# A change to a kernel

A Trainium2 kernel in raw Bass. Each change is traced through the code before it is run; then its result is given, and at the end why.

## The inputs

From the reference program:

~~~python
D_MODEL = 1024
BATCH = 1
SEQ = 256
DEPTH = 2
A_HEADS = 4
A_HEAD_DIM = 128
D_A = A_HEADS * A_HEAD_DIM
CHUNK = 128
B_GROUPS = 4
D_B = D_MODEL - D_A
B_CONV = 3
D_IN_AB = 2 * D_A + 3 * D_B
D_RNN = D_MODEL
LRU_HEADS = 8
LRU_HEAD_DIM = D_RNN // LRU_HEADS
C_CONV = 4
LRU_C = 8.0
N_GROUPS = 4
EXPERTS_PER_GROUP = 8
N_EXPERTS = N_GROUPS * EXPERTS_PER_GROUP
TOP_K = 2
D_EXPERT = 512
MOE_BLOCK = 128
N_EVEN = (DEPTH + 1) // 2
N_ODD = DEPTH // 2
EPS = 1e-6
POOL_WINDOWS = (2, 4, 8, 16)
POOL_GROUPS = len(POOL_WINDOWS)
POOL_GROUP_DIM = D_MODEL // 8
POOL_DIM = POOL_GROUPS * POOL_GROUP_DIM
POOL_WMAX = max(POOL_WINDOWS)
HEAD_DIM = 64
N_Q_HEADS = D_MODEL // 128
N_KV_HEADS = 2
GQA_GROUP = N_Q_HEADS // N_KV_HEADS
ATTN_DIM = N_Q_HEADS * HEAD_DIM
KV_DIM = N_KV_HEADS * HEAD_DIM
WINDOW = 128
BLOCK = 128
ROPE_THETA = 500000.0
ROT_DIM = HEAD_DIM // 4
N_BRANCHES = 2
IN_DIM = POOL_DIM + ATTN_DIM + 2 * KV_DIM + N_BRANCHES * D_MODEL
D_FF = 2816
def setup_inputs(seed=0):
    out = dict(first_inputs(seed))
    for name, value in second_inputs(seed + 1).items():
        if name != "x":
            out[name + "_2"] = value
    return out
def setup_inputs(seed=0):
    import zlib
    import numpy as np
    out = dict(_drawn_inputs(seed))
    spreads = {}
    factors = {'c_b_a': 8.0,
     'c_b_x': 5.849,
     'moe_b_rg': 4.089,
     'q_norm_2': 8.0,
     'k_norm_2': 8.0,
     'sinks_2': 46.118}
    for name, (base, spread) in spreads.items():
        noise = np.random.default_rng([zlib.crc32(name.encode()), seed]).standard_normal(out[name].shape)
        drawn = base * np.exp(spread * noise) if base else spread * noise
        out[name] = __import__('jax').numpy.asarray(drawn.astype(out[name].dtype))
    for name, factor in factors.items():
        out[name] = (out[name] * factor).astype(out[name].dtype)
    return out
~~~

## The kernel

This version passes the check below. Parts that the changes do not touch are left out, as marked.

~~~python
import numpy as np
import concourse.bass as bass
from concourse import mybir
from concourse.alu_op_type import AluOpType as ALU
F32 = mybir.dt.float32
I32 = mybir.dt.int32
BF16 = mybir.dt.bfloat16
F32R = mybir.dt.float32r
ACTF = mybir.ActivationFunctionType
X = mybir.AxisListType.X
P = 128
D = 1024
KD = D // P
T = 256
# ... lines 15 to 18 left out
N_GROUPS, PER_GROUP = 4, 8
N_EXP = N_GROUPS * PER_GROUP
D_EXP = 512
FE = D_EXP // P
CAP = 32
QUAD = P // CAP
QUADS = N_EXP // QUAD
# ... lines 26 to 31 stand in the diff
WINDOWS = (2, 4, 8, 16)
EDGE = max(WINDOWS)
ROT = HD // 4
HALF_ROT = ROT // 2
NEG = -1e30
RING = 6
CHUNK = 256
RING_F = KD * CHUNK
EXP_F = KD * D_EXP
WORK_F = 8912
SCRATCH_F = 10080
def constant_table():
    i = np.arange(P)
    parts = [("ident", np.eye(P)), ("ones", np.ones((P, P))), ("mean", np.full((P, P), 1.0 / D))]
    parts.append(("causal", (i[None, :] <= i[:, None]) * 1.0))
    parts.append(("before", (i[:, None] < i[None, :]) * 1.0))
    parts.append(("eps", np.full((P, 1), EPS)))
    parts.append(("iota", np.tile(np.arange(CAP, dtype=np.float64), (P, 1))))
    parts.append(("rank", np.tile(PER_GROUP - np.arange(PER_GROUP), (P, 1))))
# ... lines 51 to 56 left out
    parts.append(("rcount", np.tile(cnt.reshape(1, -1), (P, 1))))
# ... lines 58 to 64 left out
    return where, np.concatenate([v for _, v in parts], axis=1).astype(np.float32)
def small_layout():
    cols = [("norm_mix_g", 2 * KD), ("norm_ffn_g", 2 * KD), ("norm_final_g", KD),
# ... lines 68 to 73 left out
    for name, n in cols:
        where[name] = (at, n)
        at += n
    return where, at
def dense_chunks():
    def cols(n, l, c0, w=CHUNK):
        return lambda f: of_rows(f(n, l)[:, c0:c0 + w])
    def of_rows(w):
# ... lines 82 to 89 stand in the diff
        return lambda f: f(n, l)[:, c0:c0 + 512].reshape(2, 4, HD, 512).swapaxes(1, 2).reshape(P, -1)
    chunks = []
    chunks += [(("ab", j), wide("ab_w_in", 0, 2 * CHUNK, j), j > 0) for j in range(2)]
    chunks += [(("ab", 2 + j), cols("ab_w_in", 0, c * CHUNK), True) for j, c in enumerate((0, 1, 6, 7, 8, 9, 4, 5))]
    chunks += [(("ab", 10 + c), cols("ab_w_out", 0, c * CHUNK), True) for c in range(4)]
    chunks += [(("lru", c), cols("c_w_in", 0, (4 + c) * CHUNK), c > 0) for c in range(4)]
# ... lines 96 to 109 stand in the diff
            chunks += [((s, 2 + j), cols("w_in_2", l, c * CHUNK), True) for j, c in enumerate([4, 0, 1] + list(range(5, 13)))]
            chunks.append(((s, "pool_w"), heads_of("pool_w_2", l), False))
            chunks += [((s, "wp", c), cols("w_pool_branch_2", l, c * 512, 512), True) for c in range(2)]
            chunks += [((s, "wa", c), attn_rows("w_attn_branch_2", l, c * 512), True) for c in range(2)]
            chunks += [((s, 13 + c), cols("w_out_2", l, c * CHUNK), True) for c in range(4)]
    return chunks
# ... lines 116 to 119 left out
    def up(self, *event):
        self.n += self.step
        self.at[event] = self.n
        return self.sem
# ... lines 124 to 128 left out
    def wait_ge(self, signal, *event):
        value = signal.value(event)
        if self.seen.get(signal.name, 0) < value:
            self.seen[signal.name] = value
            self.e.wait_ge(signal.sem, value)
def build(nc, a, out, known):
    G, V, S, TE = nc.gpsimd, nc.vector, nc.scalar, nc.tensor
    PE, ACT, DVE, POOL, SP = (Waiting(e) for e in (nc.tensor, nc.scalar, nc.vector, nc.gpsimd, nc.sync))
    mm = nc.tensor.matmul
# ... lines 138 to 142 left out
    products = signal("products")
    rounded = signal("rounded")
    acted = signal("acted")
    remainder = signal("remainder")
    vec = signal("vec")
# ... lines 148 to 158 left out
    cw, _ = constant_table()
# ... lines 160 to 163 left out
    def place(name, n, dt=F32, at=None):
        if at is None:
            at = top[0]
            top[0] += (4 * n + 63) // 64 * 64
        return nc.alloc_sbuf_tensor_at(name, [P, n], dt, offset=at)[:, :], at
    def k_view(ap, n):
        return ap.rearrange("p (k n) -> p k n", n=n)
    consts, consts_at = place("consts", n_const)
    small, _ = place("small", n_small)
    xflat, _ = place("xT", KD * T)
    hflat, h_at = place("hT", KD * T)
    xT, hT = k_view(xflat, T), k_view(hflat, T)
    work, work_at = place("work", WORK_F)
    rinv, _ = place("rinv", T + 8)
    root_inverse, rinv, of_token = rinv, rinv[:, 0:T], rinv[:, T:T + TT]
    both = [place(n, KD)[0] for n in ("gain_both", "gain_squared")]
    most_tokens, _ = place("most_tokens", 2, I32)
    zeros, _ = place("zeros", 256, F32)
    zeros = nc.alloc_sbuf_tensor_at("zeros16", [P, 512], BF16, offset=_)[:, :]
    rank_of = nc.alloc_sbuf_tensor_at("rank_of16", [P, 2 * P], BF16, offset=consts_at + 4 * cw["causal"][0])[:, :]
    before16, ones16 = rank_of[:, 0:P], rank_of[:, P:2 * P]
    probe, _ = place("probe", 1)
    n_route = KD * (N_GROUPS + N_EXP)
    routers, _ = place("routers", 2 * n_route)
    w_route = [k_view(routers[:, l * n_route:(l + 1) * n_route], N_GROUPS + N_EXP) for l in range(2)]
    dense, dense_at = place("dense_ring", RING * RING_F)
    dense_ring = [dense[:, s * RING_F:(s + 1) * RING_F] for s in range(RING)]
    ring3, ring3_at = place("expert_ring_a", 3 * EXP_F)
    lent, lent_at = place("expert_ring_b", 3 * EXP_F)
    spare_place, spare_at = place("spare_place", EXP_F)
    assert top[0] <= nc.sbuf_top
    expert_ring = [m[:, s * EXP_F:(s + 1) * EXP_F] for m in (ring3, lent) for s in range(3)]
    extra = [dense[:, s * EXP_F:(s + 1) * EXP_F] for s in range(3)]
    further_places = [work[:, 0:EXP_F], spare_place]
    w_halves = [[place(f"w_{h}{i}", RING_F, F32R, where + 4 * j * RING_F)[0] for j, h in enumerate(("hi", "lo"))]
                for i, where in enumerate((lent_at, lent_at + 8 * RING_F, spare_at))]
# ... lines 200 to 207 stand in the diff
    again_done = {(l, tag): (nc.alloc_semaphore(f"pe_{tag}{l}"), nc.alloc_semaphore(f"act_{tag}{l}"),
                             nc.alloc_semaphore(f"dve_{tag}{l}"),
                             [nc.alloc_semaphore(f"matrix{s}_{tag}{l}") for s in range(RING)],
                             nc.alloc_semaphore(f"shift_{tag}{l}"))
                  for l in range(2) for tag in ("more", "rest")}
    turns = nc.alloc_semaphore("turns")
# ... lines 214 to 237 left out
    silu_g, hidT, hid = ([wk(2 * P) for _ in range(2)] for _ in range(3))
# ... lines 239 to 252 left out
    def rows(m):
        return m.rearrange("p a (r j) -> p (a r) j", j=PER_GROUP)
# ... lines 255 to 263 left out
    hid_f = [work[:, (2 + i) * GF * T:(3 + i) * GF * T] for i in range(2)]
# ... lines 265 to 295 left out
    chunks = dense_chunks()
# ... lines 297 to 300 left out
    halves_of = {key: n % 2 for n, key in enumerate(early)} | {key: n % 3 for n, key in enumerate(halved[len(early):])}
    held_by, held_before = {}, {}
    for key in halved:
# ... lines 304 to 312 left out
        return key[1] in ("d", "wp", "wa") or key[0] in AS_COLUMNS and key[1] in (0, 1)
# ... lines 314 to 322 left out
    STAGES = ["ab", "moe0", "lru", "moe1", "f10", "m0", "f20", "f11", "m1", "f21"]
# ... lines 324 to 326 left out
    before = dict(zip(STAGES, ["in"] + STAGES))
# ... lines 328 to 335 left out
    def after_of(s):
        return STAGES[STAGES.index(s) + 1] if s != STAGES[-1] else None
# ... lines 338 to 349 left out
    def seq(ins, *event):
        ins.then_inc(vec.up(*event), 1)
        DVE.e.wait_ge(vec.sem, vec.n)
        DVE.seen[vec.name] = vec.n
# ... lines 354 to 356 left out
    def pair(ap, q):
        return ap[:, 2 * q:2 * q + 2, :]
    whole_h = view(work, 0, KD)
    def two(b):
        return b.rearrange("p (f t) -> p f t", f=2)
# ... lines 362 to 364 left out
    LAST_PAIR = 2 * QUADS - 1
    FIRST_XS_BANK = (0, 1, 6, 7)
    def places(l):
# ... lines 368 to 379 left out
        last, after = {}, []
# ... lines 381 to 385 left out
    def number_of(pr, s):
        first = (LAST_PAIR - 1) * RING
# ... lines 388 to 391 left out
    def numbered(n):
        first = (LAST_PAIR - 1) * RING
# ... lines 394 to 411 left out
    def pe_program(_):
        emptied = [()] * 8
        def claim(b, *by):
            if emptied[b]:
                PE.wait_ge(*emptied[b])
            emptied[b] = by
# ... lines 418 to 422 left out
        def triple(o, w, x, start, stop, **kw):
            mm(o, w[0], x[0], start=start, stop=False, **kw)
            mm(o, w[0], x[1], start=False, stop=False, **kw)
            return mm(o, w[1], x[0], start=False, stop=stop, **kw)
# ... lines 427 to 440 left out
        def tile_products(key, b, ready, x=h_halves, ks=range(KD), between=None):
            w = weights(key)
            for f in range(2):
                if f and between:
                    between()
                PE.wait_ge(remainder, key, f)
# ... lines 447 to 451 left out
        def rows_in_steps(key, b, ready, steps, x=h_halves, said=None):
# ... lines 453 to 464 left out
        def split_products(key, b, s, between=None):
# ... lines 466 to 477 left out
        def split_by_rows(key, b, s):
# ... lines 479 to 485 left out
            for f in range(2):
                PE.wait_ge(remainder, key, f)
                for k in range(KD):
                    ins = mm(bank[b + f][:, 0:T], w[1][:, f, k, :], h_halves[0][:, k, :], start=False, stop=k == KD - 1,
                             skip_group_check=True)
# ... lines 491 to 513 left out
        def project(s, first, ready, ks=range(KD), x=h_halves, steps=((0, 1, 2, 3, 4, 5), (6, 7))):
            after = after_of(s)
# ... lines 516 to 661 left out
        def moe(l):
# ... lines 663 to 678 left out
            mm(b7[:, 2 * N_EXP:3 * N_EXP], ones16, chosen[:, 1, :], start=False, stop=True).then_inc(
# ... lines 680 to 695 left out
        def gate_up(pr, m, matrix, ks=range(KD)):
# ... lines 697 to 706 left out
        def down(pr, x, f, w, b, cols, parts):
            c = (f % 2) * P + x * 2 * CAP + (f // 2) * CAP
            r0 = (2 * pr + x) * CAP
            w = w.rearrange("p (q f n) -> p q f n", f=FE, n=CHUNK)
            return mm(bank[b][r0:r0 + CAP, cols], hidT[pr][:, c:c + CAP], w[:, parts, f, :], start=f == 0, stop=f == FE - 1)
# ... lines 712 to 726 left out
        def gates_of(l, pair, m):
            matrix = []
            for x in range(2):
                where, event = matrix_event(l, pair, 2 * m + x)
                PE.wait_ge(event, l, pair, 2 * m + x)
# ... lines 732 to 769 left out
        def quad(l, qd):
# ... lines 771 to 781 left out
            for pr in range(2):
# ... lines 783 to 786 left out
                PE.wait_ge(vec, "hid", l, qd, pr)
                claim(4, vec, "hidT", l, qd, pr)
                transposes(4, hid[pr]).then_inc(products.up("hidT", l, qd, pr), 1)
# ... lines 790 to 802 left out
                down_pair(pr, matrix).then_inc(products.up("down", l, 2 * qd + pr), 1)
# ... lines 804 to 813 left out
        def last_downs(l):
            matrix = [matrix_event(l, LAST_PAIR - 1 + pr, 4 + x)[0] for pr in range(2) for x in range(2)]
            for q in range(4):
# ... lines 817 to 822 left out
                ins.then_inc(products.up("down", l, LAST_PAIR, *((q,) if q < 3 else ())), 1)
# ... lines 824 to 838 left out
        def further(l, tag, passes):
            fp, fa, fv, fm, _ = again_done[l, tag]
            with TE.Fori(0, passes) as p:
                with TE.Fori(0, QUADS) as g:
# ... lines 843 to 849 left out
                    for pr in range(2):
# ... lines 851 to 855 left out
                        transposes(4, hid[pr]).then_inc(fp, 1)
# ... lines 857 to 860 left out
                    for q, b in enumerate((5, 0, 1, 4)):
# ... lines 862 to 864 left out
        def ffn(s):
            def gate_up_of(g):
                mean_in = ("g", 1) if s == "f10" else None
                for kind, b in GLU_BANK.items():
                    key = (s, kind[0], g)
                    for f in range(2):
                        claim(b + f, *((acted, "part") if key in AS_LOADED else (vec, "joined")), s, kind, g)
                    if key in AS_LOADED:
                        first_products(s, b)
                    else:
                        if (kind, g) == ("gate", 0):
                            split_by_rows(key, b, s)
                            continue
# ... lines 878 to 908 stand in the diff
                b = 1 + j if j < 3 else 6 + j % 2
                if j < 2:
                    if j == 0:
                        claim(1, acted, "qkv", s, 0)
                        claim(2, acted, "qkv", s, 1)
# ... lines 914 to 916 left out
                elif j == 2:
# ... lines 918 to 953 left out
            PE.wait_ge(remainder, "poolY", s, 3)
# ... lines 955 to 983 left out
            PE.wait_ge(remainder, "oT", s, 1)
# ... lines 985 to 987 left out
        def branch(s, br, i):
# ... lines 989 to 991 left out
            PE.wait_ge(remainder, key, 1)
            w = [k_view(m, 512) for m in w_halves[halves_of[key]]]
            b = BRANCH_BANK[br][i]
            claim(b, vec, "merge", s, br, i)
            for f in range(2):
                for k in range(4):
                    ins = triple(bank[b][:, f * T:(f + 1) * T], [v[:, k, (2 * q + f) * P:(2 * q + f + 1) * P] for v in w],
# ... lines 999 to 1004 left out
                lru()
        for l in range(2):
            ffn(f"f1{l}")
            mix(l)
            ffn(f"f2{l}")
# ... lines 1010 to 1017 stand in the diff
    def act_program(_):
        probes = [0]
        def table(function):
            if probes[0]:
                ACT.wait_ge(acted, "probe", probes[0])
            probes[0] += 1
            S.activation(probe[:, :], zeros[:, 0:2].bitcast(F32), function).then_inc(acted.up("probe", probes[0]), 1)
        def hi(key, halves=(0, 1)):
            ACT.wait_ge(dense_loaded[place_of[key]], *key)
            for f in halves:
                if held_before[key]:
                    ACT.wait_ge(products, *used(held_before[key], f))
                if key[0] in ("lru", "f10"):
                    where = ("b", halves_of[key]) if halves_of[key] < 2 else ("w", 1)
                    ACT.wait_ge(products, *last_of(0 if key[0] == "lru" else 1, *where))
                S.copy(half_of(key, f, 0), tile_of(slot(key), key, f)).then_inc(rounded.up(key, f), 1)
        def square_for_tokens(s, q):
# ... lines 1035 to 1037 left out
            S.activation(pair(squares_of_moe, q), pair(xT, q), ACTF.Square).then_inc(acted.up("sq", s, q), 1)
        def gained(s, q):
            ACT.wait_ge(*x_event(s, q))
            if s == "lru":
                ACT.wait_ge(products, *last_of(0, "b", 2))
            elif s == "f10":
                ACT.wait_ge(products, *last_of(1, "b", 2))
                ACT.wait_ge(vec, "gain_both")
            elif halves_free[s]:
                ACT.wait_ge(products, *halves_free[s])
            for k in (2 * q, 2 * q + 1):
                S.activation(h_halves[0][:, k, :], xT[:, k, :], ACTF.Copy, scale=GAIN[s][:, k:k + 1]).then_inc(
                    rounded.up("h", s, k), 1)
        def whole(s, ks=range(KD)):
            for k in ks:
# ... lines 1053 to 1055 left out
                S.activation(whole_h[:, k, :], xT[:, k, :], ACTF.Copy, scale=GAIN[s][:, k:k + 1]).then_inc(
                    acted.up("whole", s, k), 1)
        def squares(s):
# ... lines 1059 to 1062 left out
            for q in range(4):
                S.activation(pair(hT, q), pair(xT, q), ACTF.Square).then_inc(acted.up("sq", s, q), 1)
# ... lines 1065 to 1068 left out
        def ab():
# ... lines 1070 to 1085 left out
            for j in range(2):
                hi(("ab", 4 + j))
                ACT.wait_ge(vec, "us", j)
                S.activation(pair(ab_y, j), pair(ab_y, j), ACTF.Gelu_apprx_tanh).then_inc(acted.up("u", j), 1)
            ACT.wait_ge(products, "wsT")
            S.copy(wsT.rearrange("p h t -> p (h t)"), bank[2]).then_inc(acted.up("wsT"), 1)
# ... lines 1092 to 1102 left out
            for q in (0, 2, 1, 3):
                ACT.wait_ge(products, ("ab", 9), *(("rows", q) if q < 3 else (1,)))
                ACT.wait_ge(vec, *(("yb", q - 2) if q > 1 else ("ya", 2 * q + 1)))
                S.copy(pair(h_halves[0], q), pair(ab_y, q)).then_inc(rounded.up("y", q), 1)
            hi(("ab", 11))
            project("ab", 10, [("ab", 12), ("ab", 13)])
        def project(s, first, ahead):
            after = after_of(s)
# ... lines 1111 to 1118 left out
        def lru():
# ... lines 1120 to 1134 left out
            def gates(g):
# ... lines 1136 to 1144 left out
                for h in (2 * g, 2 * g + 1):
                    less = lru_cst[:, 1, h:h + 1]
                    ins = S.activation(hT[:, h, :], lru_ra[:, h, :], ACTF.Tanh, bias=less, scale=less)
                ins.then_inc(acted.up("less", g), 1)
                ACT.wait_ge(acted, "less", g)
# ... lines 1150 to 1166 left out
            for g in range(4):
                ACT.wait_ge(vec, "factor", g)
                S.activation(pair(hT, g), pair(hT, g), ACTF.Sqrt).then_inc(acted.up("root", g), 1)
            for j in range(4):
                ACT.wait_ge(vec, "scaled_gate", j)
                S.activation(pair(lru_gate, j), pair(lru_gate, j), ACTF.Gelu_apprx_tanh).then_inc(acted.up("gelu", j), 1)
            hi(("lru", 10))
            hi(("lru", 11))
            for g in range(4):
                ACT.wait_ge(vec, "gy", g)
                ACT.wait_ge(products, ("lru", 7), 1)
                S.copy(pair(h_halves[0], g), pair(lru_gate, g)).then_inc(rounded.up("gy", g), 1)
# ... lines 1179 to 1208 left out
        def quad(l, qd):
            if qd:
                ACT.wait_ge(products, "gather", l, qd, 0)
                ACT.wait_ge(products, "gu", l, 2 * qd - 1, 1)
                S.copy(xs[:, 0:4, :].rearrange("p k c -> p (k c)"), bank[0]).then_inc(acted.up("xs", l, qd), 1)
            else:
                for i, b in enumerate(FIRST_XS_BANK):
                    ACT.wait_ge(products, "gather", l, 0, i)
                    S.copy(xs[:, 2 * i:2 * i + 2, :].rearrange("p k c -> p (k c)"), bank[b][:, 0:2 * P]).then_inc(
# ... lines 1218 to 1221 left out
            S.copy(spread, bank[5][:, 0:T]).then_inc(acted.up("spread", l, qd), 1)
            for pr in range(2):
                ACT.wait_ge(products, "gu", l, 2 * qd + pr, 1)
                if qd:
                    ACT.wait_ge(vec, "hid", l, qd - 1, pr)
# ... lines 1227 to 1229 left out
            if qd == QUADS - 1:
                for q in range(4):
                    ACT.wait_ge(products, "down", l, LAST_PAIR, *((q,) if q < 3 else ()))
                    S.copy(y_slots[:, q * CHUNK:(q + 1) * CHUNK], bank[LAST_Y_BANK[q]][:, 0:CHUNK]).then_inc(
                        acted.up("y", l, qd, q), 1)
                return
            ACT.wait_ge(products, "down", l, 2 * qd + 1)
            S.copy(y_slots[:, 0:512], bank[6]).then_inc(acted.up("y", l, qd), 1)
# ... lines 1238 to 1243 left out
        def further(l, tag, passes):
            fp, fa, fv, _, _ = again_done[l, tag]
            with S.Fori(0, passes) as p:
                with S.Fori(0, QUADS) as g:
                    it = p * QUADS + g
                    S.wait_ge(fp, it * 10 + 1)
                    S.copy(xs[:, 0:4, :].rearrange("p k c -> p (k c)"), bank[0]).then_inc(fa, 1)
                    S.wait_ge(fp, it * 10 + 3)
                    S.copy(spread, bank[5][:, 0:T]).then_inc(fa, 1)
# ... lines 1253 to 1256 left out
                    S.copy(y_slots[:, 0:512], bank[6]).then_inc(fa, 1)
                    S.wait_ge(fv, it * 14 + 14)
        def ffn(s):
            if s == "f10":
                whole(s)
            hi((s, "u", 0))
            if s == "f10":
                for q in range(4):
                    gained(s, q)
                squares(s)
            def part(kind, n):
                b = GLU_BANK[kind]
                ACT.wait_ge(products, (s, kind[0], n), 1)
                if (s, kind, n) == ("f10", "gate", 0):
                    ins = S.copy(silu_f[0], bank[b])
                else:
                    if n > (s == "f10" and kind == "gate"):
                        ACT.wait_ge(vec, "joined", s, kind, n - 1)
                    ins = S.copy(two(part_f[kind]), ps[:, b:b + 2, T:2 * T])
                ins.then_inc(acted.up("part", s, kind, n), 1)
            def silu(n):
                ACT.wait_ge(vec, "gate", s, n)
# ... lines 1279 to 1287 stand in the diff
            hi((s, "u", 1))
            part("up", 0)
# ... lines 1290 to 1317 stand in the diff
            S.activation(mean_of, mean_of, ACTF.Sqrt).then_inc(acted.up("rms_final"), 1)
        def exps(s, blk):
            nm, sk, sm = stat[:, 0:8], stat[:, 16:24], stat[:, 24:32]
            ACT.wait_ge(vec, "max", s, blk)
            for h in range(N_Q):
                S.activation(prob[blk][:, h, :], prob[blk][:, h, :], ACTF.Exp, bias=nm[:, h:h + 1],
# ... lines 1324 to 1340 left out
        def mix(l):
            s = f"m{l}"
            coming = [(s, j) for j in range(2, 13)] + [(s, "wp", 0), (s, "wp", 1)]
            for j in range(13):
                if j == 10:
                    for b in range(2):
# ... lines 1347 to 1350 left out
                        ins.then_inc(rounded.up("poolY", s, b), 1)
# ... lines 1352 to 1382 left out
            for b in (0, 2, 4):
                ACT.wait_ge(products, "pT", s, b)
                S.copy(pT[:, 4 * b * P:4 * (b + 1) * P], bank[PT_BANK[b]]).then_inc(acted.up("pT", s, b), 1)
            hi((s, "wa", 0))
            for q in range(2):
                ACT.wait_ge(products, "oT", s)
                S.copy(oT[0][:, 2 * q:2 * q + 2, :], two(bank[4 + q])).then_inc(rounded.up("oT", s, q), 1)
            hi((s, "wa", 1))
            hi((s, 13))
            for q in range(4):
# ... lines 1393 to 1395 left out
                S.copy(pair(y_halves[0], q), pair(merged, q)).then_inc(rounded.up("merged", s, q), 1)
# ... lines 1397 to 1406 left out
    def dve_program(_):
        def lo(key, halves=(0, 1)):
            for f in halves:
                DVE.wait_ge(rounded, key, f)
                V.tensor_tensor(half_of(key, f, 1), tile_of(slot(key), key, f), half_of(key, f, 0).bitcast(F32),
                                ALU.subtract).then_inc(remainder.up(key, f), 1)
        def lo_pair(event, halves, src, q):
            DVE.wait_ge(rounded, *event)
            V.tensor_tensor(pair(halves[1], q), pair(src, q), pair(halves[0], q).bitcast(F32),
                            ALU.subtract).then_inc(remainder.up(*event), 1)
        def less(s, q):
            for k in (2 * q, 2 * q + 1):
                DVE.wait_ge(rounded, "h", s, k)
                DVE.wait_ge(*x_event(s, q))
                V.scalar_tensor_tensor(h_halves[1][:, k, :], xT[:, k, :], GAIN[s][:, k:k + 1], h_halves[0][:, k, :].bitcast(F32),
                                       ALU.mult, ALU.subtract).then_inc(remainder.up("h", s, k), 1)
# ... lines 1423 to 1435 left out
        def add_to_x(s, q, b, scale):
            if s == "f10":
                DVE.wait_ge(vec, "x_final", 2 * q + 1)
            xs_ = xflat[:, q * 2 * T:(q + 1) * 2 * T]
            V.scalar_tensor_tensor(xs_, bank[b], scale, xs_, ALU.mult, ALU.add).then_inc(vec.up("x", s, q), 1)
        def project(s, first, ahead, scale):
            for j in range(4):
                if j < len(ahead):
                    lo(ahead[j])
                DVE.wait_ge(products, (s, first + j), 1)
# ... lines 1446 to 1448 left out
                else:
                    for k in (2 * j, 2 * j + 1):
                        DVE.wait_ge(vec, "x", s, j)
                        V.tensor_scalar(hT[:, k, :], xT[:, k, :], GAIN[after_of(s)][:, k:k + 1], None, ALU.mult).then_inc(
# ... lines 1453 to 1460 left out
        def ab():
# ... lines 1462 to 1475 left out
            V.tensor_copy(before16, C("before")).then_inc(vec.up("before16"), 1)
            V.tensor_copy(ones16, C("ones")).then_inc(vec.up("ones16"), 1)
            sums, less_mean, std, less_std = (ab_stat[:, i:i + 2] for i in (0, 4, 8, 10))
            for j, b in enumerate((3, 4)):
                DVE.wait_ge(products, ("ab", 2 + j), 1)
                V.tensor_tensor(pair(ab_y, j), two(bank[b]), over_tiles(rinv), ALU.mult).then_inc(vec.up("us", j), 1)
# ... lines 1482 to 1509 left out
            V.tensor_tensor(pair(ab_y, 2), two(bank[3]), pair(ab_acc, 0), ALU.mult).then_inc(vec.up("yb", 0), 1)
# ... lines 1511 to 1526 left out
            V.tensor_tensor(pair(ab_y, 3), two(bank[4]), pair(ab_acc, 1), ALU.mult).then_inc(vec.up("yb", 1), 1)
# ... lines 1528 to 1680 left out
        def weigh(l):
# ... lines 1682 to 1689 left out
            first, second = one1[:, :, of_groups], one2[:, :, of_groups]
# ... lines 1691 to 1722 left out
        def quad(l, qd):
# ... lines 1724 to 1740 left out
            for pr in range(2):
# ... lines 1742 to 1744 left out
                hid_of(pr).then_inc(vec.up("hid", l, qd, pr), 1)
                DVE.wait_ge(products, "hidT", l, qd, pr)
                if qd:
                    DVE.wait_ge(products, "down", l, 2 * (qd - 1) + pr)
                V.tensor_copy(hidT[pr], bank[4][:, 0:2 * P]).then_inc(vec.up("hidT", l, qd, pr), 1)
            if qd < QUADS - 1:
                DVE.wait_ge(products, "down", l, 2 * qd + 1)
# ... lines 1752 to 1771 left out
        def further(l, tag, passes):
            fp, fa, fv, _, shift = again_done[l, tag]
# ... lines 1774 to 1798 left out
        def final_squares():
            DVE.wait_ge(vec, "gain_squared")
            for k in range(KD):
                DVE.wait_ge(acted, "sq", "f10", k // 2)
# ... lines 1803 to 1808 left out
        def mean_final():
            DVE.wait_ge(products, "ms", "f10")
# ... lines 1811 to 1815 left out
        def x_final():
            DVE.wait_ge(acted, "rms", "f10")
            seq(V.reciprocal(rinv_final, root[:, 0:T]))
            for k in range(KD):
                V.scalar_tensor_tensor(xT[:, k, :], xT[:, k, :], FINAL[:, k:k + 1], rinv_final, ALU.mult, ALU.mult).then_inc(
                    vec.up("x_final", k), 1)
        def ffn(s):
            if s == "f10":
                lo((s, "u", 0), (0,))
                for q in range(4):
                    less(s, q)
# ... lines 1827 to 1829 left out
            def joined(kind, n):
                b, to = GLU_BANK[kind], (silu_f if kind == "gate" else hid_f)[n % 2]
                if n >= 2:
                    DVE.wait_ge(vec, "hid", s, n - 2)
                    DVE.wait_ge(rounded, "hid", s, n - 2)
                    DVE.wait_ge(remainder, "hid", s, n - 2)
                DVE.wait_ge(acted, "part", s, kind, n)
                V.tensor_tensor(two(to), ps[:, b:b + 2, 0:T], two(part_f[kind]), ALU.add).then_inc(vec.up("joined", s, kind, n), 1)
            def scaled(kind, n):
                to = (silu_f if kind == "gate" else hid_f)[n % 2]
                DVE.wait_ge(*((acted, "part") if (s, kind, n) == ("f10", "gate", 0) else (vec, "joined")), s, kind, n)
                V.tensor_tensor(two(to), two(to), over_tiles(rinv), ALU.mult).then_inc(vec.up(kind, s, n), 1)
            def hidden(n):
# ... lines 1843 to 1854 stand in the diff
            if s == "f10":
                final_squares()
                joined("up", 0)
                mean_final()
                lo((s, "u", 1), (0,))
# ... lines 1860 to 1862 left out
            else:
                joined("gate", 0)
                lo((s, "u", 1))
                joined("up", 0)
                reciprocal_later(s)
# ... lines 1868 to 1898 stand in the diff
            mf = ms.rearrange("p a u -> p (a u)")
            DVE.wait_ge(acted, "qk_sq", s)
            seq(V.tensor_reduce(mf, sf, X, ALU.add))
            seq(V.tensor_scalar(mf, mf, 1.0 / HD, EPS, ALU.mult, ALU.add), "qk_ms", s)
            yield
# ... lines 1904 to 1959 left out
        def mix(l):
# ... lines 1961 to 1964 left out
            for j in range(13):
# ... lines 1966 to 1973 left out
                elif 3 <= j < 5:
# ... lines 1975 to 1977 left out
                    V.tensor_tensor(uT[:, 2 * (j - 3):2 * (j - 3) + 2, EDGE:], two(bank[b]), over_tiles(rinv), ALU.mult).then_inc(
                        vec.up("u", s, j), 1)
                elif j >= 5:
                    b, c = 6 + j % 2, 2 * (j - 5)
                    DVE.wait_ge(products, (s, j), 1)
                    V.tensor_tensor(sig[:, c:c + 2, :], two(bank[b]), over_tiles(rinv), ALU.mult).then_inc(
# ... lines 1984 to 1994 left out
                elif j == 10:
                    next(own)
                    for g in range(4):
                        DVE.wait_ge(rounded, "poolY", s, g // 2)
                        V.scalar_tensor_tensor(poolY[1][:, g, :], bank[g // 2][:, (g % 2) * T:(g % 2 + 1) * T],
                                               small_of("pool_scale_2", l * 4 + g, 1), poolY[0][:, g, :].bitcast(F32),
                                               ALU.mult, ALU.subtract).then_inc(remainder.up("poolY", s, g), 1)
# ... lines 2002 to 2010 left out
            for q in range(2):
                DVE.wait_ge(rounded, "oT", s, q)
                V.tensor_tensor(oT[1][:, 2 * q:2 * q + 2, :], two(bank[4 + q]), oT[0][:, 2 * q:2 * q + 2, :].bitcast(F32),
                                ALU.subtract).then_inc(remainder.up("oT", s, q), 1)
# ... lines 2015 to 2062 left out
    def sp_program(_):
# ... lines 2064 to 2072 left out
        def dense_load(n):
            key = order[n]
            if n >= RING:
                old = order[n - RING]
                if old in splits:
                    SP.wait_ge(remainder, old, 1)
# ... lines 2079 to 2102 left out
        def piece(l, n, i, parts, said_by=None, last=None):
# ... lines 2104 to 2142 left out
        def further(l, tag, passes):
            fp, fa, fv, fm, _ = again_done[l, tag]
# ... lines 2145 to 2174 left out
        for l in range(2):
            last = order.index(("ab", 13) if l == 0 else ("lru", 11)) + 1
# ... lines 2177 to 2225 left out
def lay_out(inputs):
# ... lines 2227 to 2247 left out
    chunks = dense_chunks()
    dense = np.zeros((len(chunks), P, RING_F), np.float32)
    for i, (_, layout, _) in enumerate(chunks):
# ... lines 2251 to 2256 left out
    for _ in range(2):
# ... lines 2258 to 2270 left out
~~~

## The check

Each version is built for the chip and then run in the instruction-level simulator with its race detector on. The run must end, and the outputs must be finite and agree with the reference within bounds. A version can fail by a data race, a semaphore race, a deadlock, NaN or inf, wrong values, a read of memory that it has not written, or a refusal by the build. The simulator fills memory that was never written with NaN and refuses most reads of bytes that still belong to an earlier tile.

## Change 1, to the kernel above

~~~diff
--- before.py
+++ after.py
@@ -26,6 +26,9 @@
 D_FF = 2816
 GF = 2
 N_GRP = D_FF // P // GF
+N_F = D_FF // P
+E_ROWS = -(-N_F // KD)
+LAST_OF_FFN = [("e", 0), ("e", 1), ("d", N_GRP // 2), ("e", 2), ("e", 3), ("e", 4), ("e", 5)]
 HD = 64
 N_Q, N_KV = 8, 2
 N_HEADS = N_Q + N_KV
@@ -82,8 +85,11 @@
         return w.reshape(-1, P, w.shape[1]).swapaxes(0, 1).reshape(P, -1)
     def wide(n, l, c0, half):
         return lambda f: of_rows(f(n, l)[half * D // 2:(half + 1) * D // 2, c0:c0 + 2 * CHUNK])
-    def rows(n, l, g):
-        return lambda f: of_rows(f(n, l)[g * GF * P:(g + 1) * GF * P])
+    def first_columns(n, l, j):
+        return lambda f: of_rows(f(n, l)[j * D // 2:(j + 1) * D // 2, 0:D // 2])
+    def last_columns(n, l, i):
+        c, r = divmod(i, E_ROWS)
+        return lambda f: of_rows(f(n, l)[r * D:(r + 1) * D, D // 2 + c * CHUNK:D // 2 + (c + 1) * CHUNK])
     def heads_of(n, l):
         return lambda f: f(n, l).swapaxes(0, 1).reshape(P, -1)
     def attn_rows(n, l, c0):
@@ -96,14 +102,18 @@
     chunks += [(("lru", n), heads_of(n, 0), False) for n in ("c_w_a", "c_w_x")]
     chunks += [(("lru", 4 + c), cols("c_w_in", 0, c * CHUNK), True) for c in range(4)]
     chunks += [(("lru", 8 + c), cols("c_w_out", 0, c * CHUNK), c >= 2) for c in range(4)]
-    ffn_order = [("g", 0), ("u", 0), ("g", 1), ("u", 1)]
+    ffn_order = []
     for n in range(N_GRP):
-        ffn_order += [("d", n)] + ([("g", n + 2), ("u", n + 2)] if n + 2 < N_GRP else [])
+        ffn_order += [("g", n), ("u", n)] + ([("d", n // 2 - 1)] if n and n % 2 == 0 else [])
+    ffn_order += LAST_OF_FFN
     for l in range(2):
         for s, w in ((f"f1{l}", "w_ffn1"), (f"m{l}", None), (f"f2{l}", "w_ffn2")):
             if w:
                 for kind, g in ffn_order:
-                    piece = rows(w + "_down_2", l, g) if kind == "d" else cols(w + "_gu_2", l, g * CHUNK + (D_FF if kind == "u" else 0))
+                    if kind in "de":
+                        chunks.append(((s, kind, g), (first_columns, last_columns)[kind == "e"](w + "_down_2", l, g), True))
+                        continue
+                    piece = cols(w + "_gu_2", l, g * CHUNK + (D_FF if kind == "u" else 0))
                     chunks.append(((s, kind, g), piece, (s, kind, g) != ("f10", "g", 0)))
                 continue
             chunks += [((s, j), wide("w_in_2", l, 2 * CHUNK, j), True) for j in range(2)]
@@ -200,8 +210,8 @@
     h_both, _ = place("h_both", 2 * KD * T, F32R, lent_at + 16 * RING_F)
     h_pairs = k_view(h_both, 2 * T)
     h_halves = [h_pairs[:, :, j * T:(j + 1) * T] for j in range(2)]
-    hid_halves = [[place(f"hid_{h}{i}", GF * T, F32R, ring3_at + 4 * (2 * i + j) * GF * T)[0]
-                   for j, h in enumerate(("hi", "lo"))] for i in range(2)]
+    hid_both, _ = place("hid_both", N_F * 2 * T, F32R, ring3_at)
+    hid_pairs = k_view(hid_both, 2 * T)
     scratch, _ = place("scratch", SCRATCH_F, F32, ring3_at + 16 * GF * T)
     ps = nc.alloc_psum_tensor("ps", [P, 8, 512], F32)
     bank = [ps[:, b, :] for b in range(8)]
@@ -878,31 +888,50 @@
                         split_products(key, b, s, (lambda: square_mean(s, 7)) if key[1:] == mean_in else None)
                 if g == 0 and not mean_in:
                     square_mean(s, 7)
-            def down(g):
-                key, x = (s, "d", g), hid_halves[g % 2]
+            def first_columns(j):
+                key = (s, "d", j)
+                w = [k_view(m, D // 2) for m in w_halves[halves_of[key]]]
+                if j == 0:
+                    for dt in range(4):
+                        claim(4 + dt, vec, "x", s, dt // 2)
+                for h in range(2 if 4 * j + 4 <= N_F else 1):
+                    fs = (2 * h, 2 * h + 1)
+                    PE.wait_ge(remainder, "hid", s, 2 * j + h)
+                    PE.wait_ge(rounded, key, h)
+                    for dt in range(4):
+                        for f in fs:
+                            mm(bank[4 + dt], w[0][:, f, dt * P:(dt + 1) * P], hid_pairs[:, 4 * j + f, :], start=j == f == 0,
+                               stop=False, skip_group_check=True)
+                    PE.wait_ge(remainder, key, h if 4 * j + 4 <= N_F else 1)
+                    for dt in range(4):
+                        for f in fs:
+                            ins = mm(bank[4 + dt][:, 0:T], w[1][:, f, dt * P:(dt + 1) * P], hid_pairs[:, 4 * j + f, 0:T],
+                                     start=False, stop=False, skip_group_check=True)
+                    ins.then_inc(products.up(key, h if 4 * j + 4 <= N_F else 1), 1)
+            def last_columns(i):
+                key = (s, "e", i)
                 w = weights(key)
-                PE.wait_ge(remainder, "hid", s, g)
-                last = g == N_GRP - 1
-                steps = [(f, k) for f in range(GF) for k in range(KD)]
-                if last:
-                    steps = [(f, k) for q in range(4) for f in range(GF) for k in (2 * q, 2 * q + 1)]
-                    PE.wait_ge(remainder, key, 1)
-                for n, (f, k) in enumerate(steps):
+                c, r = divmod(i, E_ROWS)
+                ks = range(min(KD, N_F - r * KD))
+                for f in range(2):
+                    if r == 0:
+                        claim(2 * c + f, vec, "x", s, 2 + c)
+                    PE.wait_ge(rounded, key, f)
+                    for k in ks:
+                        PE.wait_ge(remainder, "hid", s, (r * KD + k) // GF)
+                        mm(bank[2 * c + f], w[0][:, f, k, :], hid_pairs[:, r * KD + k, :], start=r == k == 0, stop=False,
+                           skip_group_check=True)
                     PE.wait_ge(remainder, key, f)
-                    ins = triple(bank[4 + k // 2][:, (k % 2) * T:(k % 2 + 1) * T], [v[:, f, k, :] for v in w],
-                                 [h[:, f * T:(f + 1) * T] for h in x], g == f == k % 2 == 0, False, skip_group_check=True)
-                    if last and n % 4 == 3:
-                        ins.then_inc(products.up(key, "q", n // 4), 1)
-                    elif not last and k == KD - 1:
-                        ins.then_inc(products.up(key, f), 1)
-            gate_up_of(0)
-            for g in range(1, N_GRP):
+                    for k in ks:
+                        ins = mm(bank[2 * c + f][:, 0:T], w[1][:, f, k, :], hid_pairs[:, r * KD + k, 0:T], start=False, stop=False,
+                                 skip_group_check=True)
+                    ins.then_inc(products.up(key, f), 1)
+            for g in range(N_GRP):
                 gate_up_of(g)
-                if g == 1:
-                    for q in range(4):
-                        claim(4 + q, vec, "x", s, q)
-                down(g - 1)
-            down(N_GRP - 1)
+                if g and g % 2 == 0:
+                    first_columns(g // 2 - 1)
+            for kind, i in LAST_OF_FFN:
+                (first_columns if kind == "d" else last_columns)(i)
         def mix(l):
             s = f"m{l}"
             for j in range(13):
@@ -1010,8 +1039,8 @@
     def used(key, f):
         if by_rows(key) and key[1] in (0, 1) or key[0][0] == "m" and key[1] == 2:
             return key, 1
-        if key[1] == "d" and key[2] == N_GRP - 1:
-            return key, "q", 3
+        if key[1:] == ("d", N_GRP // 2):
+            return key, 1
         if key[1] in ("wp", "wa"):
             return "branch", key[0], int(key[1] == "wa"), 2 * key[2] + 1
         return key, f
@@ -1279,9 +1308,7 @@
                 S.activation(silu_f[n % 2], silu_f[n % 2], ACTF.Silu).then_inc(acted.up("silu", s, n), 1)
             def hid_hi(n):
                 ACT.wait_ge(vec, "hid", s, n)
-                if n >= 2:
-                    ACT.wait_ge(products, (s, "d", n - 2), 1)
-                S.copy(hid_halves[n % 2][0], hid_f[n % 2]).then_inc(rounded.up("hid", s, n), 1)
+                S.copy(hid_pairs[:, 2 * n:2 * n + 2, 0:T], two(hid_f[n % 2])).then_inc(rounded.up("hid", s, n), 1)
             last = N_GRP - 1
             hi((s, "g", 1))
             part("gate", 0)
@@ -1290,28 +1317,37 @@
             if s == "f10":
                 rms_final()
             rms_later(s, 7)
-            hi((s, "d", 0))
             silu(0)
             hid_hi(0)
             for n in range(1, N_GRP):
-                if n > 1:
-                    hi((s, "d", n - 1))
                 part("gate", n)
-                hi((s, "d", n) if n == last else (s, "g", n + 1))
+                hi((s, "d", n // 2 - 1) if n % 2 == 0 else (s, "g", n + 1))
                 silu(n)
                 part("up", n)
-                if n < last:
+                if n % 2:
                     hi((s, "u", n + 1))
+                elif n < last:
+                    hi((s, "g", n + 1))
+                else:
+                    hi((s, "e", 0))
                 hid_hi(n)
-            if s != "f21":
-                after = STAGES[STAGES.index(s) + 1]
-                if after[0] == "m":
-                    hi((after, 0))
-                    hi((after, 1))
-                else:
-                    hi((after, "g", 0))
-                for q in range(4):
-                    gained(after, q)
+                if n % 2 == 0:
+                    hi((s, "u", n + 1) if n < last else (s, "e", 1))
+            after = after_of(s)
+            hi((s, "d", N_GRP // 2))
+            hi((s, "e", 2))
+            if after:
+                gained(after, 0)
+                gained(after, 1)
+            hi((s, "e", 3))
+            hi((s, "e", 4))
+            if after:
+                gained(after, 2)
+            hi((s, "e", 5))
+            if after:
+                for key in [(after, 0), (after, 1)] if after[0] == "m" else [(after, "g", 0)]:
+                    hi(key)
+                gained(after, 3)
                 squares(after)
         def rms_final():
             ACT.wait_ge(vec, "mean_of")
@@ -1843,12 +1879,11 @@
                 DVE.wait_ge(acted, "silu", s, n)
                 DVE.wait_ge(vec, "up", s, n)
                 V.tensor_tensor(hid_f[n % 2], silu_f[n % 2], hid_f[n % 2], ALU.mult).then_inc(vec.up("hid", s, n), 1)
-                if n == 0:
-                    lo((s, "d", 0), (0,))
                 DVE.wait_ge(rounded, "hid", s, n)
                 DVE.wait_ge(vec, "hid", s, n)
-                V.tensor_tensor(hid_halves[n % 2][1], hid_f[n % 2], hid_halves[n % 2][0].bitcast(F32),
-                                ALU.subtract).then_inc(remainder.up("hid", s, n), 1)
+                V.tensor_tensor(hid_pairs[:, 2 * n:2 * n + 2, T:2 * T], two(hid_f[n % 2]),
+                                hid_pairs[:, 2 * n:2 * n + 2, 0:T].bitcast(F32), ALU.subtract).then_inc(
+                                    remainder.up("hid", s, n), 1)
             last = N_GRP - 1
             sum_squares(s)
             lo((s, "g", 1))
@@ -1868,31 +1903,58 @@
                 scaled("gate", 0)
             scaled("up", 0)
             hidden(0)
-            lo((s, "d", 0), (1,))
             for n in range(1, N_GRP):
-                if n > 1:
-                    lo((s, "d", n - 1))
                 joined("gate", n)
                 scaled("gate", n)
-                lo((s, "d", n) if n == last else (s, "g", n + 1))
+                lo((s, "d", n // 2 - 1) if n % 2 == 0 else (s, "g", n + 1))
                 joined("up", n)
                 scaled("up", n)
-                if n < last:
+                if n % 2:
                     lo((s, "u", n + 1))
+                elif n < last:
+                    lo((s, "g", n + 1))
+                else:
+                    lo((s, "e", 0))
                 hidden(n)
+                if n % 2 == 0:
+                    lo((s, "u", n + 1) if n < last else (s, "e", 1))
                 if s == "f10" and n == 1:
                     x_final()
-            key = (s, "d", last)
-            if s != "f21":
-                after = STAGES[STAGES.index(s) + 1]
+            after = after_of(s)
+            lo((s, "d", N_GRP // 2))
+            lo((s, "e", 2))
+            for q in range(2):
+                DVE.wait_ge(products, (s, "d", N_GRP // 2), 1)
+                add_both(s, q)
+                if after:
+                    less(after, q)
+            lo((s, "e", 3))
+            lo((s, "e", 4))
+            DVE.wait_ge(products, (s, "e", 2), 1)
+            add_both(s, 2)
+            if after:
+                less(after, 2)
+            lo((s, "e", 5))
+            if after:
                 lo((after, 0) if after[0] == "m" else (after, "g", 0))
-            for q in range(4):
-                DVE.wait_ge(products, key, "q", q)
-                add_to_x(s, q, 4 + q, 0.5)
-                if s != "f21" and q:
-                    less(after, q - 1)
-            if s != "f21":
+            for f in range(2):
+                DVE.wait_ge(products, (s, "e", 5), f)
+                add_tile(s, f)
+            if after:
                 less(after, 3)
+        def add_both(s, q):
+            if s == "f10":
+                DVE.wait_ge(vec, "x_final", 2 * q + 1)
+            b, x = (4, 6, 0)[q], pair(xT, q)
+            seq(V.scalar_tensor_tensor(x, ps[:, b:b + 2, 0:T], 0.5, x, ALU.mult, ALU.add))
+            V.scalar_tensor_tensor(x, ps[:, b:b + 2, T:2 * T], 0.5, x, ALU.mult, ALU.add).then_inc(vec.up("x", s, q), 1)
+        def add_tile(s, f):
+            if s == "f10":
+                DVE.wait_ge(vec, "x_final", 6 + f)
+            x = xT[:, 6 + f, :]
+            seq(V.scalar_tensor_tensor(x, bank[2 + f][:, 0:T], 0.5, x, ALU.mult, ALU.add))
+            ins = V.scalar_tensor_tensor(x, bank[2 + f][:, T:2 * T], 0.5, x, ALU.mult, ALU.add)
+            ins.then_inc(vec.up("x", s, *((3,) if f else (3, "first"))), 1)
         def head_norm(s):
             l = int(s[1])
             qf, sf = qk.rearrange("p a u c -> p (a u) c"), sq.rearrange("p a u c -> p (a u) c")
~~~

### Trace

1. The hunks in order.
   - Constants: `N_F`=22, `E_ROWS`=3, `LAST_OF_FFN`.
   - Layouts: `first_columns` (512 rows x 512 columns), `last_columns` (1024 rows x 256 columns).
   - Chunk order: d0..d5 and e0..e5 replace d0..d10.
   - Buffer: `hid_both`, 22x512 F32R at `ring3_at`, replaces `hid_halves`.
   - PE `ffn`: down products into banks 4-7 (d) and 0-3 (e).
   - `used`: the special case moves to d5.
   - ACT: `hid_hi`, order of `hi`, `gained`.
   - DVE: `hidden`, order of `lo`, `add_both`, `add_tile`.

2. Layout shapes. d(j) holds rows 512j.. as [4, 512], 2048 elements. d5 holds rows 2560..2816, two tiles, 1024 elements. e(i) with c,r=divmod(i,3) holds 8 tiles x 256; r=2 holds rows 2048..2816, 6 tiles, 1536 elements. Do short chunks fit? `dense = np.zeros((len(chunks), P, RING_F))` supplies padding, and the passing `heads_of("pool_w_2")` is already only 512 wide. The filling lines are left out. PE reads only valid tiles: h has one trip when 4*5+4=24>22, and `ks = range(min(KD, 22-16))` is 6.

3. Half regions. `by_rows` includes "d", so halves of d are row halves; `k_view(m, D // 2)` with f 0,1 is elements 0..1023, half 0, matching h=0. "e" is not by rows, so it is split by columns and `weights(key)[:, f, k, :]` is read as for gate and up. d5 reads half 0 only, yet waits `remainder, key, 1` and signals (key,1). `used` returns (key,1) for both halves, so the next writer is held. Other d signal (key,0) and (key,1), e signals (key,f). Every name in `used` has an increment.

4. Rotation and order. The chunk order is g0 u0 g1 u1 g2 u2 d0 g3 u3 g4 u4 d1 ... g10 u10 d4 e0 e1 d5 e2 e3 e4 e5.
   - ACT n=1 does g2, u2; n=2 does d0, g3, then u3 after `hid_hi(2)`; n=3 does g4, u4; n=10 does d4, e0, e1. This is the same sequence, and DVE `lo` mirrors it.
   - PE runs gate_up(2), d0, gate_up(3), and so on: also the same.

5. Can a three-place rotation block? d0 reuses u1's place and PE has passed it. g3 reuses g2's, after `part("up", 2)`. g4 reuses d0's: at n=3 `part("gate", 3)` has already waited for PE work issued after d0. d0 needs hid 0 and 1 only, both made before n=2. At n=10: d4 reuses u9's, e0 g10's, e1 u10's. No cycle.

6. Tail. ACT: hi d5 (needs d4), hi e2 (needs e0), gained 0,1, hi e3 (e1), hi e4 (d5), gained 2, hi e5 (e2), next keys (e3, e4), gained 3.
   - DVE: lo d5, lo e2, add 0,1 with `less`, lo e3, lo e4, add 2, `less` 2, lo e5, lo next, add tiles, `less` 3.
   - PE: e0, e1, d5, e2, e3, e4, e5. DVE's add 0 needs d5, which needs lo d5, already issued. Add 2 needs e2, whose lo came earlier. lo e5 needs hi e5, after gained 2, after add 2. PE e5 then needs lo e5. Each link points backwards; the deadlock question closes. For f21 `after` is None and all its uses are guarded.

7. Hid data. For n=10 the write is `hid_pairs[:, 20:22, ...]`, in range of 22. ACT writes columns 0:T, DVE writes T:2T after `DVE.wait_ge(rounded, "hid", s, n)`. PE waits `remainder, "hid"` before reading: d(j) h uses group 2j+h, d5 uses group 10, e uses (r*8+k)//2, so 0..3, 4..7, 8..10. All match. The removed wait on `(s, "d", n - 2)` protected a two-place buffer; there is now one place per group within a stage.

8. Across stages. f11's `hid_hi(0)` overwrites f20's hid 0. ACT has by then waited, through `part("gate", 0)`, on `products` of f11, a count reached only after f20's e5 on the same PE queue. The Trainium skill's TensorE page says matmuls start and complete in program order, so the earlier reads have finished.

9. Space overlap. `hid_both` is 22*512*4=45056 B; ring3 is 49152 B, so it fits. But scratch starts at ring3_at+8192 and runs 40320 B to 48512, so hid groups n>=2 lie on scratch. Is something live there during an ffn? The printed ffn buffers, `silu_f` aside (its line is left out), include `hid_f` in `work` and squares in hT. `part_f`, `root` and the scratch views are in lines left out.
   - Root-like data in f10 is spent by `x_final`, which DVE issues before `hid` 2, so before the first overlapping write.
   - Mix writes by ACT and DVE after an ffn follow their waits on new PE products, or on e5 for DVE. Whether Pool prepares scratch earlier cannot be seen in the printed lines.
   - For f10, expert weights in ring3 are read by moe1 matmuls earlier on PE, so the same count covers them.

10. PSUM. d: banks 4+dt hold tiles 0..3; start only at j=0,f=0, once per bank over all 512 columns. Then w_lo adds into 0:T with start=False. The Trainium skill's PSUM page says a matmul without the first flag accumulates where the bit is set; the first 512-wide matmul sets all of them, so both halves accumulate. e: banks 2c+f, start at r=k=0, likewise. `claim(2 * c + f)` at r=0 waits for the last joined; banks 4-7 are claimed at j=0 after gate_up(2), past the bank-7 mean. One matmul writes 512 fp32, exactly a bank.

11. Sums. The left half is w_hi x_hi + w_lo x_hi, the right half w_hi x_lo; `add_both` adds each with 0.5. q=0 reads banks 4,5, q=1 banks 6,7, q=2 banks 0,1; `add_tile` reads 2+f into tile 6+f. Columns 512+256c are tiles 4+2c, so indices agree. The second in-place add follows a `seq` wait, so no stale DVE read.
   - Collisions: adds 0,1 wait for d5 while PE moves to banks 0,1; add 2 waits for e2 while PE fills 2,3; `add_tile` f=0 reads bank 2 while PE can only be in bank 3. Different banks each time. Each DVE operation has one PSUM input.

12. x signals. "x",s,0..3 all exist; tile 6 uses (3,"first") and tile 7 uses 3, so a wait on 3 covers both. f10 waits `x_final` 2q+1 and 6+f. `gained(after, 0)` overwrites h_halves during e-products, which read only hid; gate and up have ended.

13. Weighing. No printed line fails. The riskiest access is hid groups 2..10 over scratch; the visible closing line is `ACT.wait_ge(products, (s, kind[0], n), 1)` together with PE order, with unseen scratch uses as the remaining doubt. A pass is forecast.

Verdict before the run: it passes the check (chance of passing: 77 in 100).

### Result

The version passed the check. It also gave the right result on a Trainium2 chip.

## Why change 1 passed

A near version failed with a data race:

~~~text
RaceCondition: Single-core race (core 0)
WRITE(w_hi1_69) without proper synchronization with prior op READ(w_hi1_69) which is DVE instruction #1416, but this WRITE is only synchronized with DVE instructions through #1415.
Prior Instruction I-18413 : DVE TensorTensor wait:S[rounded]>=522 out=[dt.float32r@w_lo1_70_set+1024:[[2048, 128], [1, 1024]]] in=[dt.float32@dense_ring_63_set+11264:[[12288, 128], [1, 1024]], dt.float32@w_hi1_69_set+1024:[[2048, 128], [1, 1024]]] op=AluOpType.subtract  update:S[remainder]++1
[cut]
~~~

From that version to this one:

~~~diff
--- before.py
+++ after.py
@@ -903,5 +903,5 @@
                             mm(bank[4 + dt], w[0][:, f, dt * P:(dt + 1) * P], hid_pairs[:, 4 * j + f, :], start=j == f == 0,
                                stop=False, skip_group_check=True)
-                    PE.wait_ge(remainder, key, h)
+                    PE.wait_ge(remainder, key, h if 4 * j + 4 <= N_F else 1)
                     for dt in range(4):
                         for f in fs:
~~~

The weak point is d5, the down chunk with index `N_GRP // 2`. It has 22 - 20 = 2 valid tiles, so PE runs only h=0 and multiplies only half 0. ACT and DVE nevertheless fill both halves: `hi` writes w_hi half 1, and `lo` reads it.

`used` gives `return key, 1` for both halves, so for that place `hi` itself waits only for the product signal PE raises after its one trip. Where no other wait of the writer covers DVE's read, that signal must therefore also imply that DVE has finished half 1. `PE.wait_ge(remainder, key, h if 4 * j + 4 <= N_F else 1)` makes it so: PE waits for remainder (key, 1), which DVE raises when its half 1 subtract completes.

The near version waited with `h`, which is 0 here. Its message fits: the DVE TensorTensor read `w_hi1_69_set+1024`, the second 1024 elements, as instruction #1416, while the write was ordered only through #1415, likely the half 0 subtract. The message does not print the writer; with the rotation of three it is likely `hi((s, "e", 4))`.

The deciding rule, from the code and the message, is that a write must be ordered after every earlier reader, including a DVE read of a half PE never uses. This version passed in the simulator and gave the right result on the chip.

The trace in hindsight. The forecast was right. Step 3 decided it: it saw that d5 "reads half 0 only, yet waits `remainder, key, 1`" and that `used` returns (key,1). It did not say that the wait protects DVE's read of half 1, and step 13 ranked the scratch overlap as riskiest instead.

Step 11's "PE can only be in bank 3" is not established by printed lines, since PE may go on to the next stage; `claim(2 * c + f, vec, "x", s, 2 + c)` is the firmer guard for a new owner of those banks.

Step 3 takes the printed `return key[1] in ("d", "wp", "wa") or key[0] in AS_COLUMNS and key[1] in (0, 1)` as the body of `by_rows`, whose `def` line is left out; step 9's scratch users rest on left-out lines. The pass shows no detected race there in the tested run.

To carry over. When a shorter last chunk makes PE skip a half that other engines still round and subtract, check that the signal freeing the place also follows their reads of the skipped half.
